# A change to a kernel

A Trainium2 kernel in Tile. Each change is traced through the code before it is run; then its result is given, and at the end why.

## The inputs

From the reference program:

~~~python
D_MODEL = 1024
BATCH = 1
SEQ = 2048
DEPTH = 1
CTX_LEN = 256
GRID_W = 64
D_MIX = D_MODEL
HEAD_DIM = 64
D_POOL = D_MIX // 4
D_RWKV = (D_MIX - D_POOL) // 2
D_HGRN = D_MIX - D_POOL - D_RWKV
POOL_WINDOWS = (2, 4, 8, 16)
N_POOL_GROUPS = len(POOL_WINDOWS)
POOL_GROUP = D_POOL // N_POOL_GROUPS
H_RWKV = D_RWKV // HEAD_DIM
H_HGRN = D_HGRN // HEAD_DIM
LORA_W = 64
LORA_A = 64
N_DIR = 2
HGRN_CHUNK = 32
D_RWKV_IN = 3 * D_RWKV + N_DIR * (LORA_W + LORA_A)
D_IN = D_POOL + D_RWKV_IN + 2 * D_HGRN + N_DIR * D_HGRN + D_MIX
ALPHA = float((2 * DEPTH) ** 0.25)
BETA = float((8 * DEPTH) ** -0.25)
LN_EPS = 1e-5
GN_EPS = 64e-5
RMS_EPS = 1e-6
kernel_name = "hybrid_pool_rwkv7_hgrn2_flow_block"
_drawn_inputs = setup_inputs
def setup_inputs(seed: int = 0) -> dict:
    key = jax.random.key(seed)
    ks = jax.random.split(key, 24)
    f32 = jnp.float32
    def nrm(k, shape, scale):
        return scale * jax.random.normal(k, shape, f32)
    return {
        "x": nrm(ks[0], (BATCH, SEQ, D_MODEL), 1.0),
        "c": nrm(ks[1], (BATCH, D_MODEL), 1.0),
        "ctx": nrm(ks[2], (BATCH, CTX_LEN, D_MODEL), 1.0),
        "c_ctx": nrm(ks[3], (D_MODEL,), 1.0),
        "mod_w": nrm(ks[4], (DEPTH, D_MODEL, 3 * D_MODEL), D_MODEL ** -0.5),
        "mod_b": nrm(ks[5], (DEPTH, 3 * D_MODEL), 0.02),
        "w_in": nrm(ks[6], (DEPTH, D_MODEL, D_IN), D_MODEL ** -0.5),
        "rwkv_shift": jnp.array([0.25, 0.5, 0.25], f32)[None, :, None] + nrm(ks[7], (DEPTH, 3, D_RWKV_IN), 0.05),
        "pool_w": nrm(ks[8], (DEPTH, N_POOL_GROUPS, POOL_GROUP, POOL_GROUP), POOL_GROUP ** -0.5),
        "pool_scale": 1.0 + nrm(ks[9], (DEPTH, D_POOL), 0.1),
        "rwkv_w0": jax.random.uniform(ks[10], (DEPTH, N_DIR, D_RWKV), f32, minval=-5.0, maxval=-0.5),
        "rwkv_w_up": nrm(ks[11], (DEPTH, N_DIR, LORA_W, D_RWKV), 0.5 * LORA_W ** -0.5),
        "rwkv_a0": nrm(ks[12], (DEPTH, N_DIR, D_RWKV), 0.1),
        "rwkv_a_up": nrm(ks[13], (DEPTH, N_DIR, LORA_A, D_RWKV), LORA_A ** -0.5),
        "rwkv_k_k": 0.85 + nrm(ks[14], (DEPTH, D_RWKV), 0.05),
        "rwkv_k_a": 1.0 + nrm(ks[15], (DEPTH, D_RWKV), 0.05),
        "rwkv_r_k": nrm(ks[16], (DEPTH, N_DIR, H_RWKV, HEAD_DIM), 0.1),
        "rwkv_gn_g": 1.0 + nrm(ks[17], (DEPTH, D_RWKV), 0.05),
        "rwkv_gn_b": nrm(ks[18], (DEPTH, D_RWKV), 0.02),
        "hgrn_lb_logits": nrm(ks[19], (N_DIR, DEPTH, D_HGRN), 0.5),
        "hgrn_norm_g": 1.0 + nrm(ks[20], (DEPTH, D_HGRN), 0.05),
        "w_out": nrm(ks[21], (DEPTH, D_MIX, D_MODEL), BETA * D_MIX ** -0.5),
        "ln_g": 1.0 + nrm(ks[22], (DEPTH, D_MODEL), 0.05),
        "ln_b": nrm(ks[23], (DEPTH, D_MODEL), 0.02),
    }
def setup_inputs(seed=0):
    import zlib
    import numpy as np
    out = dict(_drawn_inputs(seed))
    spreads = {}
    factors = {'ctx': 3.867,
     'c_ctx': 3.811,
     'mod_b': 3.877,
     'pool_scale': 4.506,
     'rwkv_w_up': 3.446,
     'rwkv_a0': 8.0,
     'rwkv_gn_g': 7.823,
     'rwkv_gn_b': 38.52,
     'hgrn_norm_g': 7.361,
     'ln_b': 2.913}
    for name, (base, spread) in spreads.items():
        noise = np.random.default_rng([zlib.crc32(name.encode()), seed]).standard_normal(out[name].shape)
        drawn = base * np.exp(spread * noise) if base else spread * noise
        out[name] = jnp.asarray(drawn.astype(out[name].dtype))
    for name, factor in factors.items():
        out[name] = (out[name] * factor).astype(out[name].dtype)
    return out
~~~

## The kernel

This version passes the check below. Parts that the changes do not touch are left out, as marked.

~~~python
import math
from contextlib import ExitStack
from itertools import chain
import numpy as np
import concourse.bass as bass
import concourse.tile as tile
from concourse import mybir
from concourse._compat import with_exitstack
F32 = mybir.dt.float32
F32R = mybir.dt.float32r
I32 = mybir.dt.int32
AF = mybir.ActivationFunctionType
ALU = mybir.AluOpType
AX = mybir.AxisListType
PSUM = bass.MemoryType.PSUM
DRAM = bass.MemoryType.DRAM
P = 128
D = 1024
KB = 8
T = 2048
TCTX = 256
NT = T + TCTX
NTB = NT // P
NPR = 3
CH = 64
NCH = NT // CH
# ... lines 27 to 44 stand in the diff
ROWP = PADL + GRID + PADR
ALPHA = float(2 ** 0.25)
DEC = -math.exp(-0.5)
LN_EPS, GN_EPS, RMS_EPS, KK_EPS = 1e-5, 64e-5, 1e-6, 1e-12
LEVELS = (1, 2, 4, 8, 16, 32)
B_POOL, B_R, B_K, B_V, B_XW, B_XA, B_Q, B_I, B_Z, B_G = 0, 2, 5, 8, 11, 12, 13, 16, 19, 25
WITH_CTX = range(B_I, B_G)
# ... lines 52 to 57 left out
C_ID = _cols(P)
# ... lines 59 to 64 left out
C_LVL = [[_cols(CH // 2) for _ in LEVELS] for _ in range(2)]
N_RES = _off
# ... lines 67 to 83 left out
def constants():
# ... lines 85 to 93 left out
    for b in range(2):
        for h in range(2):
            w = (2, 4, 8, 16)[2 * b + h]
            left, right = w // 2, w - 1 - w // 2
# ... lines 98 to 107 left out
        for li, b in enumerate(LEVELS):
# ... lines 109 to 114 left out
def hybrid_block(ctx: ExitStack, tc: tile.TileContext, x, ctxt, mod_w, w_in, w_up, a_up, pool_w,
                 w_out, rows, prm_d, cst_d, out, dbg=None):
    nc = tc.nc
    V, S, G, PE, SP = nc.vector, nc.scalar, nc.gpsimd, nc.tensor, nc.sync
    cpool = ctx.enter_context(tc.tile_pool(name="const", bufs=1))
    dram = ctx.enter_context(tc.tile_pool(name="scr", bufs=1, space=DRAM))
    cst = cpool.tile([P, N_RES], F32, name="cst")
    prm = cpool.tile([P, N_PRM], F32, name="prm")
    SP.dma_start(out=prm, in_=prm_d)
    SP.dma_start(out=cst, in_=cst_d[:, 0:N_RES])
    ident = cst[:, C_ID]
# ... lines 126 to 130 left out
    def scr(name, shape):
        t_ = dram.tile(shape, F32, name=name)
        return t_
    s_x = scr("s_x", [P, KB, NT])
# ... lines 135 to 141 left out
    s_g = scr("s_g", [8, P, T])
    s_pool = scr("s_pool", [2, P, T])
    s_y = scr("s_y", [2, T, 384])
    s_o = scr("s_o", [2, T, 384])
    s_gate = scr("s_gate", [1, D])
    mods = cpool.tile([P, 16, 2], F32, name="mods")
    sil = cpool.tile([P, KB, 2], F32, name="sil")
    S.activation(out=sil, in_=prm[:, Q_C].rearrange("p (k j) -> p k j", j=2), func=AF.Silu)
    ka1 = cpool.tile([P, 3], F32, name="ka1")
    V.tensor_scalar(out=ka1, in0=prm[:, Q_KA], scalar1=-1.0, scalar2=1.0, op0=ALU.mult, op1=ALU.add)
# ... lines 152 to 155 left out
    V.tensor_tensor(out=lbe, in0=prm[:, Q_LB], in1=prm[:, Q_LB], op=ALU.subtract)
    S.activation(out=lbe, in_=lbe, func=AF.Exp)
    V.reciprocal(out=lbw, in_=lbe)
    V.tensor_tensor(out=lbw, in0=lbe, in1=lbw, op=ALU.mult)
    V.tensor_tensor(out=lb, in0=lbw, in1=lbw, op=ALU.subtract)
    V.tensor_scalar(out=lb, in0=lb, scalar1=0.0, scalar2=None, op0=ALU.max)
    V.tensor_scalar(out=lb1, in0=lb, scalar1=-1.0, scalar2=1.0, op0=ALU.mult, op1=ALU.add)
    def layer_stats(pool, src, e):
# ... lines 164 to 166 left out
        mv = pool.tile([P, 2], F32, name="ln_mv")
        V.bn_aggr(out=mv, in_=st)
        rs = pool.tile([P, 1], F32, name="ln_rs")
        S.activation(out=rs, in_=mv[:, 1:2], func=AF.Sqrt, bias=eps[e], scale=1.0)
        V.reciprocal(out=rs, in_=rs)
        return mv[:, 0:1], rs
    lup = cpool.tile([P, 2, 384], F32, name="lup")
    SP.dma_start(out=lup[:, 0, :], in_=w_up)
# ... lines 175 to 186 stand in the diff
        G.memset(zero, 0.0)
        rst = xp.tile([P, TG], F32, name="rst")
        G.memset(rst, 1.0)
        G.memset(rst[:, 0:TG:CH], 0.0)
        with ExitStack() as pa:
            mp = pa.enter_context(tc.tile_pool(name="modw", bufs=3, reuse_waits="tile"))
            psm = pa.enter_context(tc.tile_pool(name="psm", bufs=1, space=PSUM, reuse_waits="tile"))
# ... lines 194 to 226 stand in the diff
        groups = [8] + list(range(8))
        def x_group(g):
            which = 0 if g < 8 else 1
            xts = []
            for j in range(2):
                src = x if g < 8 else ctxt
                r0 = (TG * g if g < 8 else 0) + P * j
                xt = t4.tile([P, D], F32, name="xt")
                S.dma_start(out=xt, in_=src[r0:r0 + P, :])
                mu, rs = layer_stats(sm, xt, LN_EPS)
                nm_ = sm.tile([P, 1], F32, name="nm")
# ... lines 238 to 241 left out
            for k2 in range(KB // 2):
                pt = pst.tile([P, 2, TG], F32, name="pt")
# ... lines 244 to 253 left out
        def split_group(xm):
            xh = xp.tile([P, KB, TG + 2], F32R, name="xh", bufs=2)
            xl = xp.tile([P, KB, TG + 2], F32R, name="xl", bufs=2)
# ... lines 257 to 259 left out
        def halo(g, cur, prev_cols, nxt):
            xh, xl = cur
# ... lines 262 to 268 left out
        def conv_block(blk, cur):
            xh, xl = cur
            j = blk - B_R
            ps = psp.tile([P, 512], F32, name="ps")
# ... lines 273 to 287 left out
            pl = psx.tile([P, 2, TG], F32, name="px")
# ... lines 289 to 306 left out
            pk = psx.tile([P, 2, TG], F32, name="px")
# ... lines 308 to 313 left out
        def values(g, p, v):
            tok = slice(TG * g, TG * g + TG)
            pt = psx.tile([P, 2, TG], F32, name="px")
# ... lines 317 to 322 left out
        def chunk_factors(g, p, d, st, k, kk, r):
# ... lines 324 to 338 left out
            pr, vr = PV[d]
            kr = sg.tile([P, NCG, 2 * CH], F32, name="kr")
            bk = sg.tile([P, NCG, 2 * CH], F32, name="bk")
# ... lines 342 to 354 left out
            if r is not None:
# ... lines 356 to 359 left out
                else:
                    bon = st["bon", p]
                    V.scalar_tensor_tensor(out=bon, in0=km, scalar=pc(Q_RK, 3 + p), in1=bon, op0=ALU.mult, op1=ALU.add)
                    V.tensor_tensor(out=bon, in0=bon, in1=r, op=ALU.mult)
        def bonus(g, p, st, v):
            pk = psx.tile([P, 2, TG], F32, name="px")
            PE.matmul(pk[:, 0, :], blk1, st["bon", p], start=True, stop=True)
            bo = small("bo")
            V.tensor_tensor(out=bo, in0=pk[:, 0, :], in1=v, op=ALU.mult)
            SP.dma_start(out=s_bon[p][:, TG * g:TG * g + TG], in_=bo)
# ... lines 370 to 375 stand in the diff
        ng, nb_ = len(groups), len(order)
        keep = xp.tile([P, KB, 2, ng], F32, name="keep")
        V.tensor_copy(out=keep[:, :, 0:1, 0], in_=xm[:, :, 0:1])
        V.tensor_copy(out=keep[:, :, 1:2, 0], in_=xm[:, :, TG - 1:TG])
        def next_x(gi):
            st_["xm"] = x_group(groups[gi])
            V.tensor_copy(out=keep[:, :, 0:1, gi], in_=st_["xm"][:, :, 0:1])
            V.tensor_copy(out=keep[:, :, 1:2, gi], in_=st_["xm"][:, :, TG - 1:TG])
        st_ = {}
        next_x(1)
        for gi, g in enumerate(groups):
# ... lines 387 to 409 left out
            for bi, blk in enumerate(order):
                if gi == 0:
                    load_weights(blk)
                if lat or not B_R <= blk < B_R + 3:
                    u[blk] = conv_block(blk, xs_[gi])
                for f in todo.pop(s0 + bi, ()):
                    f()
                if bi == XS and gi + 1 < ng:
                    xs_[gi + 1] = split_group(st_["xm"])
                if bi == XN and gi + 2 < ng:
                    next_x(gi + 2)
# ... lines 421 to 483 stand in the diff
            if func is None:
# ... lines 485 to 491 stand in the diff
            e = pool.tile([P, 512], F32, name="fe", bufs=2)
            S.copy(out=e[:, 0:n], in_=ps)
            pt = px_pool.tile([P, 512], F32, name="pa")
            for j in range(n // P):
# ... lines 496 to 502 stand in the diff
        def sink(pool, px_pool, sl, n, ps):
            nr = n // GRID
            pu = pool.tile([P, 8, ROWP], F32, name="fpu")
            cs = pool.tile([P, 8, ROWP], F32, name="fcs")
            G.memset(pu, 0.0)
            S.copy(out=pu[:, 0:nr, PADL:PADL + GRID], in_=ps.rearrange("p (r t) -> p r t", t=GRID))
            for r in range(nr):
                V.tensor_tensor_scan(out=cs[:, r, :], data0=cst[:, C_PRST], data1=pu[:, r, :], initial=0.0,
                                     op0=ALU.mult, op1=ALU.add)
            pd_ = pool.tile([P, 512], F32, name="fe", bufs=2)
            pd = pd_[:, 0:n].rearrange("p (r t) -> p r t", t=GRID)
            for h in range(2):
                w = (2, 4, 8, 16)[2 * b + h]
                left, right = w // 2, w - 1 - w // 2
                q = slice(64 * h, 64 * h + 64)
                V.tensor_tensor(out=pd[q], in0=cs[q, 0:nr, PADL + right:PADL + right + GRID],
                                in1=cs[q, 0:nr, PADL - left - 1:PADL - left - 1 + GRID], op=ALU.subtract)
            V.tensor_tensor(out=pd, in0=pd, in1=cst[:, C_ICNT[b]].unsqueeze(1).broadcast_to([P, nr, GRID]), op=ALU.mult)
            V.tensor_tensor(out=pd, in0=pd, in1=pu[:, 0:nr, PADL:PADL + GRID], op=ALU.subtract)
            pk = px_pool.tile([P, 512], F32, name="pa")
# ... lines 523 to 552 stand in the diff
        zbd = [[rc.tile([P, NPR, P], F32, name=f"zbd{d}{i}") for i in range(2)] for d in range(2)]
        for d in range(2):
            for i in range(2):
                G.memset(zbd[d][i], 0.0)
        dms = [rc.tile([P, NCH, NPR, 2], F32, name=f"dms{d}") for d in range(2)]
        for d in range(2):
            G.memset(dms[d], 0.0)
            pairs = ((slice(1, 32), slice(0, 31)), (slice(33, 36), slice(32, 35)), (slice(0, 1), slice(35, 36))) \
                if d == 0 else \
                ((slice(0, 31), slice(1, 32)), (slice(32, 35), slice(33, 36)), (slice(31, 32), slice(32, 33)))
            for h in range(2):
                hh = slice(64 * h, 64 * h + 64)
                for c, q in pairs:
                    V.tensor_tensor(out=dms[d][hh, c, :, h].rearrange("q c p -> q p c"), in0=beg[hh, d, :, c],
                                    in1=end[hh, d, :, q], op=ALU.mult)
        oin = rc.tile([96, 8, 32], F32, name="oin")
        SP.dma_start(out=oin, in_=cst_d[0:96, C_OIN].rearrange("q (a t) -> q a t", t=32))
        nblk = 2 * NPR
        def chunk(d, n):
            if n < 4:
                return 32 + (n if d == 0 else 3 - n)
            return n - 4 if d == 0 else 35 - n
        ws = {}
        def start(d, n):
# ... lines 577 to 583 stand in the diff
            ws[n][d] = dict(kr=kr, at=at, c=c)
            yield 1
            for h in range(2):
                hh = slice(64 * h, 64 * h + 64)
                pa = psa.tile([P, 512], F32, name="pa")
                pv = pa[:, 0:NPR * P].rearrange("q (p t) -> q p t", t=P)
                for p in range(NPR):
                    PE.matmul(pv[:, p, :], bk[hh, p, :], kr[hh, p, :], start=True, stop=True)
                V.tensor_tensor(out=at[:, h], in0=pv, in1=cst[:, C_MASK[d]].unsqueeze(1).broadcast_to([P, NPR, P]),
# ... lines 593 to 646 left out
        def merge(n):
# ... lines 648 to 654 left out
            for d in range(2):
# ... lines 656 to 663 left out
                px = psa.tile([P, 512], F32, name="pa")
# ... lines 665 to 677 left out
        def step(d, n):
            w = ws[n][d]
            lat = n >= 4
            pr, vr = PV[d]
            uv, kr, at, bt, tt, c = w["uv"], w["kr"], w["at"], w["bt"], w["tt"], w["c"]
            zc, zn = zbd[d][n % 2], zbd[d][(n + 1) % 2]
            py = psy.tile([P, NPR, 2, CH], F32, name="py")
# ... lines 685 to 699 left out
            if n + 1 < NCH:
# ... lines 701 to 705 left out
                tz = stp.tile([P, NPR, 2, CH], F32, name=f"tz{d}")
                V.tensor_tensor(out=tz, in0=zp.unsqueeze(2).broadcast_to([P, NPR, 2, CH]),
                                in1=zc.rearrange("q p (h e) -> q p h e", h=2), op=ALU.add)
                V.tensor_tensor(out=zn.rearrange("q p (h e) -> q p h e", h=2), in0=tz,
                                in1=dms[d][:, chunk(d, n + 1), :, :].unsqueeze(3).broadcast_to([P, NPR, 2, CH]),
                                op=ALU.mult)
            if lat:
                y2 = psu.tile([P, NPR, 2, CH], F32, name="pu")
                for p in range(NPR):
                    for h in range(2):
                        q = slice(0, P) if (p, h) != (NPR - 1, 1) else pr
                        PE.matmul(y2[vr, p, h, :], at[q, h, p, vr], uv[q, p, h, :], start=True, stop=True)
# ... lines 718 to 724 stand in the diff
                return
            ws[n] = {}
            gens = [start(d, n) for d in range(2)]
            while gens:
                for g_ in list(gens):
                    if next(g_, 0) == 0:
                        gens.remove(g_)
                yield 1
        def both(n):
            gens = [step(d, n) for d in range(2)]
            while gens:
                for g_ in list(gens):
                    if next(g_, 0) == 0:
                        gens.remove(g_)
                    yield 1
        def once(f, n):
            f(n)
            yield 1
        parts = [[(T, TCTX), (0, 512)], [(512, 512), (1024, 256)], [(1280, 256), (1536, 512)]]
        blocks = [(B_Q + p, to_dram(s_q[p])) for p in range(3)] + \
# ... lines 745 to 751 stand in the diff
            at(plan, n - 4 + R_GAT, 0, 1, once(gather, n))
# ... lines 753 to 782 stand in the diff
        hdone = [0, 0]
        def hlevels(d, n, w):
            lat = n > 0
            tw = HWIN if lat else TCTX
            t0 = T if n == 0 else ((n - 1) * HWIN if d == 0 else T - n * HWIN)
            tsl = slice(t0, t0 + tw)
            f = fq.tile([P, NPR, HWIN], F32, name=f"f{d}")
            SP.dma_start(out=f[:, :, 0:tw], in_=s_z[d][:, :, tsl].rearrange("b p t -> p b t"))
            it = wk.tile([P, nm, 384], F32, name=f"it{d}")
# ... lines 792 to 800 left out
            odd, even = (1, 0) if d == 0 else (0, 1)
            if lat:
                q = fq.tile([P, NPR, HWIN], F32, name=f"q{d}")
                SP.dma_start(out=q, in_=s_q[:, :, tsl].rearrange("b p t -> p b t"))
                qp = wk.tile([P, NPR, HWIN], F32, name=f"qp{d}")
# ... lines 806 to 809 left out
                sc = wk.tile([P, 2, NPR, nm, CH], F32, name=f"sc{d}")
                w.update(qp=qp, sc=sc)
            yield 1
            def scores(src, b, par, mask, qb):
                for h in range(2):
                    hh = slice(64 * h, 64 * h + 64)
                    S.copy(out=qb[hh, :, :, h, :].rearrange("q p c (i b) -> q (p c) i b", b=b),
                           in_=src[hh].rearrange("q p (c i j b) -> q (p c) i j b", c=nch, j=2, b=b)[:, :, :, par, :])
                pl = psl.tile([P, 2, NPR, nm, CH // 2], F32, name="pl")
                for p in range(NPR):
                    for c in range(nch):
# ... lines 821 to 830 stand in the diff
                    for p in range(NPR):
                        PE.matmul(pd[:, :, p, m], q[:, p, P * m:P * m + P], hsl[:, 3 * d + p, :], start=True, stop=True)
                V.tensor_tensor(out=sc.rearrange("q h p m t -> q (h p m) t"),
                                in0=cst[:, C_DIAG].unsqueeze(1).broadcast_to([P, 2 * NPR * nm, CH]),
                                in1=pd.rearrange("q h p m -> q (h p m)").unsqueeze(2).broadcast_to(
                                    [P, 2 * NPR * nm, CH]), op=ALU.mult)
            yield 1
# ... lines 838 to 844 stand in the diff
                        v_ = t_[:, :, 0:tw].rearrange("q p (i j b) -> q p i j b", j=2, b=b)[:, :, :, par, :]
                        eng.tensor_tensor(out=v_, in0=v_, in1=tv[:, :, :, 1 - par:2 - par].broadcast_to([P, NPR, nb, b]),
                                          op=ALU.mult)
                nt_ = stp.tile([P, NPR, nb], F32, name=f"tot{d}{li}", bufs=2 if li > 3 else 1)
                V.tensor_tensor(out=nt_, in0=tv[:, :, :, 0], in1=tv[:, :, :, 1], op=ALU.mult)
                tot = nt_
                yield 1
            w["tot"] = tot
        def hsteps(d, n, w):
            lat, tw, t0, ks, it, tot = w["lat"], w["tw"], w["t0"], w["ks"], w["it"], w["tot"]
            kt = stp.tile([P, NPR, nm, P], F32, name=f"kt{d}", bufs=1)
            for p in range(NPR):
                pt = pst.tile([P, 512], F32, name="pa")[:, 0:HWIN].rearrange("q (m c) -> q m c", c=P)
# ... lines 858 to 862 left out
            po = None
            for s in range(ncw):
                c = s if d == 0 else ncw - 1 - s
                m, par = c // 2, slice(64 * (c % 2), 64 * (c % 2) + 64)
                so_, sn = sbd[d][hdone[d] % 2], sbd[d][(hdone[d] + 1) % 2]
                if lat:
                    qp, sc = w["qp"], w["sc"]
                    if s % 2 == 0:
                        po = pso.tile([P, NPR, 2, CH], F32, name="po")
                    for p in range(NPR):
                        for h in range(2):
                            PE.matmul(po[par, p, h, :], sc[par, h, p, m, :], it[par, m, P * p + 64 * h:P * p + 64 * h + 64],
                                      start=(p == 0 and h == 0), stop=False)
                    for p in range(NPR):
                        PE.matmul(po[par, p, :, :], qp[:, p, CH * c:CH * c + CH], so_[:, p, :],
                                  start=False, stop=(p == NPR - 1))
# ... lines 879 to 918 stand in the diff
                w = {}
# ... lines 920 to 934 stand in the diff
        def heads(t_):
            return t_.rearrange(h3, e=64)
        def head_rms(t_, e):
            sq = qp_.tile([P, 4, 384], F32, name="sq")
            S.activation(out=sq, in_=t_, func=AF.Square)
            ss = sm.tile([P, 24], F32, name="ss")
            V.tensor_reduce(out=ss, in_=heads(sq), axis=AX.X, op=ALU.add)
# ... lines 942 to 944 left out
        def readout(g, mix):
            sl = slice(512 * g, 512 * g + 512)
            def load(name, src):
                t_ = rc.tile([P, 4, 384], F32, name=name)
# ... lines 949 to 979 left out
            for b in range(2, KB):
                p = (b - 2) % 3
                src = ya if b < 5 else oa
                pt = psg.tile([P, 4, P], F32, name="pg")
# ... lines 984 to 997 left out
                yield 1
        def project_out(g, j, mix):
            ti = 4 * g + j
            xt = xo.tile([P, D], F32, name="xt2")
            S.dma_start(out=xt, in_=x[P * ti:P * ti + P, :])
            tj = slice(P * j, P * j + P)
# ... lines 1004 to 1012 stand in the diff
            mu, rs = layer_stats(sm, xt, LN_EPS)
            nm_ = sm.tile([P, 1], F32, name="nm2")
            V.scalar_tensor_tensor(out=nm_, in0=mu, scalar=-1.0, in1=rs, op0=ALU.mult, op1=ALU.mult)
            S.activation(out=xt, in_=xt, func=AF.Identity, scale=rs, bias=nm_)
            G.tensor_tensor(out=xt, in0=xt, in1=lng, op=ALU.mult)
            G.tensor_tensor(out=xt, in0=xt, in1=lnb, op=ALU.add)
            SP.dma_start(out=out[P * ti:P * ti + P, :], in_=xt)
# ... lines 1020 to 1024 left out
        SP.dma_start(out=lng, in_=rows[1:2, :].partition_broadcast(P))
        SP.dma_start(out=lnb, in_=rows[2:3, :].partition_broadcast(P))
# ... lines 1027 to 1032 left out
def layout(i):
# ... lines 1034 to 1055 left out
    rows = np.stack([f["mod_b"][0, 2048:], f["ln_g"][0], f["ln_b"][0]])
    w_in = np.ascontiguousarray(f["w_in"][0].reshape(KB, P, 33, P).transpose(2, 1, 0, 3))
# ... lines 1058 to 1060 left out
def kernel(**inputs):
# ... lines 1062 to 1065 left out
    for name, a in layout(inputs).items():
        a = np.ascontiguousarray(a)
        arrays[f"in_{name}_dram"] = a
        args.append(nc.dram_tensor(f"in_{name}_dram", a.shape, mybir.dt.from_np(a.dtype), kind="ExternalInput").ap())
    args.append(nc.dram_tensor("out_0_dram", (T, D), F32, kind="ExternalOutput").ap())
# ... lines 1071 to 1074 left out
~~~

## The check

Each version is built for the chip and then run in the instruction-level simulator with its race detector on. The run must end, and the outputs must be finite and agree with the reference within bounds. A version can fail by a data race, a semaphore race, a deadlock, NaN or inf, wrong values, a read of memory that it has not written, or a refusal by the build. The simulator fills memory that was never written with NaN and refuses most reads of bytes that still belong to an earlier tile. Tile gives a tile its slot at its first write; tiles of one tag take their slots in the order in which the code first writes them, while other ready work may be reordered; a deadlock over slots is found when the kernel is built.

## Change 1, to the kernel above

~~~diff
--- before.py
+++ after.py
@@ -27,18 +27,23 @@
 TG = 256
 NCG = TG // CH
 HWIN = 256
-XS, XN = 1, 3
+WB = 2
+GR = 3
+QUEUES = ("sync", "sync", "sync", "gpsimd", "gpsimd")
+FTOK = 768
+XS = 1
+XN = 4
 NG_R = 5
-R_PRE = (-0.175, 0.1313)
-R_GAT = 1.157
-R_SOL = (1.482, 1.255)
-R_MER = (3.26, 0.225)
-R_STP = (-0.1, 0.231)
-R_FIL = (0.05, 10.818)
-H_LEV = (-0.181, 0.091, 0.134)
-H_STP = (-0.172, 0.293, 0.039)
-H_FIL = (-0.106, 6.703)
-H_OW = (6.417, 12.396)
+R_PRE = (-0.157, 0.092)
+R_GAT = 1.268
+R_SOL = (1.614, 1.287)
+R_MER = (3.198, 0.225)
+R_STP = (-0.229, 0.231)
+R_FIL = (0.05, 10.8)
+H_LEV = (-0.094, 0.091, 0.105)
+H_STP = (-0.224, 0.296, 0.047)
+H_FIL = (-0.255, 10.317)
+H_OW = (6.044, 19.017)
 PV = ((slice(0, 64), slice(64, 128)), (slice(64, 128), slice(0, 64)))
 GRID = 64
 PADL, PADR = 9, 7
@@ -175,12 +180,15 @@
     SP.dma_start(out=lup[:, 1, :], in_=a_up)
     beg = cpool.tile([P, 2, NPR, NCH], F32, name="beg")
     end = cpool.tile([P, 2, NPR, NCH], F32, name="end")
-    def split_block(pool, wf, blk, wh, wl, eng):
-        SP.dma_start(out=wf, in_=w_in[blk])
+    QX, QW, QE, QY, QO = (getattr(nc, q) for q in QUEUES)
+    def split(wf, wh, wl, eng):
         S.copy(out=wh, in_=wf)
         eng.tensor_tensor(out=wl, in0=wf, in1=wh.bitcast(F32), op=ALU.subtract)
+    def split_block(wf, blk, wh, wl, eng, queue=None):
+        (queue or SP).dma_start(out=wf, in_=w_in[blk])
+        split(wf, wh, wl, eng)
     with ExitStack() as ph:
-        wres = ph.enter_context(tc.tile_pool(name="wres", bufs=1, reuse_waits="tile"))
+        wres = ph.enter_context(tc.tile_pool(name="wres", bufs=1, side="right", reuse_waits="tile"))
         xp = ph.enter_context(tc.tile_pool(name="xp", bufs=1, reuse_waits="tile"))
         t4 = ph.enter_context(tc.tile_pool(name="t4", bufs=3, reuse_waits="tile"))
         zero = xp.tile([P, KB, 1], F32, name="zero")
@@ -194,33 +202,37 @@
             mb = mp.tile([P, 16], F32, name="mb", bufs=1)
             V.tensor_copy(out=mb[:, 0:8], in_=prm[:, Q_MB][:, 0:8])
             V.tensor_scalar(out=mb[:, 8:16], in0=prm[:, Q_MB][:, 8:16], scalar1=1.0, scalar2=None, op0=ALU.add)
-            pms = [psm.tile([2, 512], F32, name=f"pm{j}") for j in range(4)]
+            pms = psm.tile([P, 512], F32, name="pm")
             for k in range(KB):
                 mt = mp.tile([P, 2048], F32, name="mt")
                 SP.dma_start(out=mt, in_=mod_w[P * k:P * k + P, 0:2048])
                 for j in range(4):
-                    PE.matmul(pms[j], sil[:, k, :], mt[:, 512 * j:512 * j + 512], start=(k == 0), stop=(k == KB - 1))
+                    PE.matmul(pms[32 * j:32 * j + 2], sil[:, k, :], mt[:, 512 * j:512 * j + 512], start=(k == 0),
+                              stop=(k == KB - 1))
             mr = mp.tile([2, 2048], F32, name="mr", bufs=1)
             pt = psm.tile([P, 16, 2], F32, name="pmt")
             for j in range(4):
-                V.tensor_copy(out=mr[:, 512 * j:512 * j + 512], in_=pms[j])
+                r2 = slice(32 * j, 32 * j + 2)
+                if j % 2:
+                    S.copy(out=mr[:, 512 * j:512 * j + 512], in_=pms[r2])
+                else:
+                    V.tensor_copy(out=mr[:, 512 * j:512 * j + 512], in_=pms[r2])
                 for q in range(4):
                     PE.transpose(out=pt[:, 4 * j + q, :], in_=mr[:, 512 * j + P * q:512 * j + P * q + P],
                                  identity=ident[0:2, 0:2])
             V.tensor_tensor(out=mods, in0=pt, in1=mb.unsqueeze(2).broadcast_to([P, 16, 2]), op=ALU.add)
-        t1 = ph.enter_context(tc.tile_pool(name="t1", bufs=30, side="right", reuse_waits="tile"))
-        sg = ph.enter_context(tc.tile_pool(name="sg", bufs=3, side="right", reuse_waits="tile"))
-        sm = ph.enter_context(tc.tile_pool(name="sm", bufs=4, side="right", reuse_waits="tile"))
+        t1 = ph.enter_context(tc.tile_pool(name="t1", bufs=30, reuse_waits="tile"))
+        sg = ph.enter_context(tc.tile_pool(name="sg", bufs=3, reuse_waits="tile"))
+        sm = ph.enter_context(tc.tile_pool(name="sm", bufs=4, reuse_waits="tile"))
         psp = ph.enter_context(tc.tile_pool(name="psp", bufs=3, space=PSUM, reuse_waits="tile"))
         pst = ph.enter_context(tc.tile_pool(name="pst", bufs=2, space=PSUM, reuse_waits="tile"))
         psx = ph.enter_context(tc.tile_pool(name="psx", bufs=3, space=PSUM, reuse_waits="tile"))
         order = [B_XW, B_XA, B_K, B_K + 1, B_K + 2, B_R, B_V, B_R + 1, B_V + 1, B_R + 2, B_V + 2]
-        whs, wls = {}, {}
+        whs = {blk: wres.tile([P, KB, P], F32R, name=f"wh{blk}") for blk in reversed(order)}
+        wls = {blk: wres.tile([P, KB, P], F32R, name=f"wl{blk}") for blk in reversed(order)}
         def load_weights(blk):
             wf = t4.tile([P, KB, P], F32, name="xt")
-            whs[blk] = wres.tile([P, KB, P], F32R, name=f"wh{blk}")
-            wls[blk] = wres.tile([P, KB, P], F32R, name=f"wl{blk}")
-            split_block(t4, wf, blk, whs[blk], wls[blk], V)
+            split_block(wf, blk, whs[blk], wls[blk], V)
         def small(name, n=TG):
             t_ = t1.tile([P, TG + 8], F32, name="t")
             return t_[:, 0:n]
@@ -370,6 +382,23 @@
         todo = {}
         def at_slot(i, f):
             todo.setdefault(i, []).append(f)
+        gacc = xp.tile([P, 512], F32, name="gacc")
+        def gate_part(k):
+            if k == 0:
+                for j in range(2):
+                    SP.dma_start(out=gacc[32 * j:32 * j + 1], in_=rows[0:1, 512 * j:512 * j + 512])
+            mt = t4.tile([P, D], F32, name="xt")
+            SP.dma_start(out=mt, in_=mod_w[P * k:P * k + P, 2048:3072])
+            pg = psx.tile([P, 2, TG], F32, name="px")
+            for j in range(2):
+                PE.matmul(pg[32 * j:32 * j + 2], sil[:, k, :], mt[:, 512 * j:512 * j + 512], start=True, stop=True)
+            for j in range(2):
+                q = slice(32 * j, 32 * j + 1)
+                V.tensor_tensor(out=gacc[q], in0=pg[q].rearrange("q a t -> q (a t)"), in1=gacc[q], op=ALU.add)
+                if k == KB - 1:
+                    SP.dma_start(out=s_gate[:, 512 * j:512 * j + 512], in_=gacc[q])
+        for k in range(KB):
+            at_slot(len(order) + 2 + GR * k, lambda k=k: gate_part(k))
         xm = x_group(groups[0])
         xs_ = {0: split_group(xm)}
         edge = {0: None}
@@ -421,63 +450,51 @@
         for i in sorted(todo):
             for f in todo[i]:
                 f()
-    def filler(pool, xpool, ps_pool, px_pool, parts, blocks, tg):
+    big = ctx.enter_context(tc.tile_pool(name="big", bufs=1, side="right", reuse_waits="tile"))
+    mid = ctx.enter_context(ExitStack())
+    fp = mid.enter_context(tc.tile_pool(name="fp", bufs=1, side="right", reuse_waits="tile"))
+    psf = mid.enter_context(tc.tile_pool(name="psf", bufs=2, space=PSUM, reuse_waits="tile"))
+    side = {}
+    def filler(parts, blocks):
         for part in parts:
             n_all = sum(n for _, n in part)
-            xh = xpool.tile([P, KB, tg], F32R, name="fx")
-            xl = xpool.tile([P, KB, tg], F32R, name="fx")
+            xh, xl = [], []
             for k in range(KB):
-                xs = pool.tile([P, tg], F32, name="fxs", bufs=2)
+                xh.append(big.tile([P, FTOK], F32R, name=f"fxh{k}"))
+                xl.append(big.tile([P, FTOK], F32R, name=f"fxl{k}"))
+                xs = fp.tile([P, FTOK], F32, name="fxs", bufs=2)
                 o = 0
                 for t0, n in part:
-                    SP.dma_start(out=xs[:, o:o + n], in_=s_x[:, k, t0:t0 + n])
+                    QX.dma_start(out=xs[:, o:o + n], in_=s_x[:, k, t0:t0 + n])
                     o += n
-                S.copy(out=xh[:, k, 0:n_all], in_=xs[:, 0:n_all])
-                V.tensor_tensor(out=xl[:, k, 0:n_all], in0=xs[:, 0:n_all], in1=xh[:, k, 0:n_all].bitcast(F32),
-                                op=ALU.subtract)
+                split(xs[:, 0:n_all], xh[k][:, 0:n_all], xl[k][:, 0:n_all], V)
             def weights(blk):
-                wf = pool.tile([P, KB, P], F32, name="fwf")
-                wh = pool.tile([P, KB, P], F32R, name="fwh", bufs=2)
-                wl = pool.tile([P, KB, P], F32R, name="fwl", bufs=2)
-                split_block(pool, wf, blk, wh, wl, G)
+                wh = fp.tile([P, KB, P], F32R, name="fwh", bufs=2)
+                wl = fp.tile([P, KB, P], F32R, name="fwl", bufs=WB)
+                wf = fp.tile([P, KB, P], F32, name="fwf")
+                split_block(wf, blk, wh, wl, G, QW)
                 return wh, wl
             nxt = weights(blocks[0][0])
             for bi, (blk, sink) in enumerate(blocks):
                 wh, wl = nxt
                 if bi + 1 < len(blocks):
                     nxt = weights(blocks[bi + 1][0])
+                xs = fp.tile([P, FTOK], F32, name="fxs", bufs=2)
                 o = 0
                 for t0, n in part:
                     sl = slice(t0, t0 + n)
                     if t0 < T or blk in WITH_CTX:
-                        ps = ps_pool.tile([P, 512], F32, name="fps")
+                        ps = psf.tile([P, 512], F32, name="fps")
                         i = 0
                         for a, b in ((wh, xh), (wl, xh), (wh, xl)):
                             for k in range(KB):
-                                PE.matmul(ps[:, 0:n], a[:, k, :], b[:, k, o:o + n], start=(i == 0), stop=(i == 23))
+                                PE.matmul(ps[:, 0:n], a[:, k, :], b[k][:, o:o + n], start=(i == 0), stop=(i == 23))
                                 i += 1
                                 if i % 6 == 0 and i < 24:
                                     yield 1
-                        sink(pool, px_pool, sl, n, ps[:, 0:n])
+                        sink(fp, side["ps"], sl, n, ps[:, 0:n])
                         yield 1
                     o += n
-    def gate_row(pool, ps_pool):
-        row = pool.tile([P, 512], F32, name="fe", bufs=2)[0:1]
-        SP.dma_start(out=row[:, 0:512], in_=rows[0:1, 0:512])
-        row2 = pool.tile([P, 512], F32, name="fe", bufs=2)[0:1]
-        SP.dma_start(out=row2[:, 0:512], in_=rows[0:1, 512:1024])
-        for j, r_ in enumerate((row, row2)):
-            pg = ps_pool.tile([P, 512], F32, name="fps")
-            for k in range(0, KB, 2):
-                mt = pool.tile([P, KB, P], F32, name="fwf")
-                mv = mt.rearrange("q (a b) c -> q a (b c)", a=2)
-                SP.dma_start(out=mv, in_=mod_w[P * k:P * k + 2 * P, 2048 + 512 * j:2560 + 512 * j].rearrange(
-                    "(a p) n -> p a n", p=P))
-                for a in range(2):
-                    PE.matmul(pg[0:2, :], sil[:, k + a, :], mv[:, a, :], start=(k + a == 0), stop=(k + a == KB - 1))
-                yield 1
-            V.tensor_tensor(out=r_[:, 0:512], in0=pg[0:1, :], in1=r_[:, 0:512], op=ALU.add)
-            SP.dma_start(out=s_gate[:, 512 * j:512 * j + 512], in_=r_[:, 0:512])
     def to_dram(dst, func=None):
         def sink(pool, px_pool, sl, n, ps):
             e = pool.tile([P, 512], F32, name="fe", bufs=2)
@@ -485,7 +502,7 @@
                 S.copy(out=e[:, 0:n], in_=ps)
             else:
                 S.activation(out=e[:, 0:n], in_=ps, func=func)
-            SP.dma_start(out=dst[:, sl], in_=e[:, 0:n])
+            QE.dma_start(out=dst[:, sl], in_=e[:, 0:n])
         return sink
     def to_tokens(dst, p):
         def sink(pool, px_pool, sl, n, ps):
@@ -496,7 +513,7 @@
                 PE.transpose(out=pt[:, P * j:P * j + P], in_=e[:, P * j:P * j + P], identity=ident)
             tk = pool.tile([P, 512], F32, name="fe", bufs=2)
             S.copy(out=tk[:, 0:n], in_=pt[:, 0:n])
-            SP.dma_start(out=dst[sl, P * p:P * p + P].rearrange("(j p) c -> p j c", p=P),
+            QE.dma_start(out=dst[sl, P * p:P * p + P].rearrange("(j p) c -> p j c", p=P),
                          in_=tk[:, 0:n].rearrange("q (j c) -> q j c", c=P))
         return sink
     def pooled(b):
@@ -523,30 +540,29 @@
             PE.matmul(pk[:, 0:n], pw[:, b, :], pd_[:, 0:n], start=True, stop=True)
             e = pool.tile([P, 512], F32, name="fe", bufs=2)
             S.activation(out=e[:, 0:n], in_=pk[:, 0:n], func=AF.Copy, scale=pc(Q_PS, b))
-            SP.dma_start(out=s_pool[b][:, sl], in_=e[:, 0:n])
+            QE.dma_start(out=s_pool[b][:, sl], in_=e[:, 0:n])
         return sink
     def run(gen, k=None):
         i = 0
         while (k is None or i < k) and next(gen, 0) != 0:
             i += 1
-    def at(plan, t_, dt, n_, gen):
+    def at(plan, t_, dt, n_, gen, rest=True):
         for i in range(n_):
-            plan.append((t_ + dt * i, len(plan), gen))
+            plan.append((t_ + dt * i, len(plan), gen, rest))
     def follow(plan):
-        for _, _, gen in sorted(plan, key=lambda e: e[:2]):
+        for _, _, gen, _ in sorted(plan, key=lambda e: e[:2]):
             run(gen, 1)
-        for _, _, gen in plan:
-            run(gen)
+        for _, _, gen, rest in plan:
+            if rest:
+                run(gen)
     pw = cpool.tile([P, 2, P], F32, name="pw")
     SP.dma_start(out=pw, in_=pool_w)
     with ExitStack() as ph:
-        fp = ph.enter_context(tc.tile_pool(name="fp", bufs=1, reuse_waits="tile"))
-        fxp = ph.enter_context(tc.tile_pool(name="fxp", bufs=2, reuse_waits="tile"))
+        wk = ph.enter_context(tc.tile_pool(name="wk", bufs=5, reuse_waits="tile"))
+        rc = ph.enter_context(tc.tile_pool(name="rc", bufs=1, reuse_waits="tile"))
+        stp = ph.enter_context(tc.tile_pool(name="stp", bufs=1, reuse_waits="tile"))
         tp = ph.enter_context(tc.tile_pool(name="tp", bufs=2, reuse_waits="tile"))
-        wk = ph.enter_context(tc.tile_pool(name="wk", bufs=5, side="right", reuse_waits="tile"))
-        rc = ph.enter_context(tc.tile_pool(name="rc", bufs=1, side="right", reuse_waits="tile"))
-        stp = ph.enter_context(tc.tile_pool(name="stp", bufs=1, side="right", reuse_waits="tile"))
-        psf = ph.enter_context(tc.tile_pool(name="psf", bufs=2, space=PSUM, reuse_waits="tile"))
+        tb = ph.enter_context(tc.tile_pool(name="tb", bufs=2, reuse_waits="tile"))
         psa = ph.enter_context(tc.tile_pool(name="psa", bufs=2, space=PSUM, reuse_waits="tile"))
         psy = ph.enter_context(tc.tile_pool(name="psy", bufs=1, space=PSUM, reuse_waits="tile"))
         psu = ph.enter_context(tc.tile_pool(name="psu", bufs=3, space=PSUM, reuse_waits="tile"))
@@ -577,7 +593,7 @@
             c = chunk(d, n)
             pr, vr = PV[d]
             kr = wk.tile([P, NPR, P], F32, name=f"kr{d}")
-            bk = tp.tile([P, NPR, P], F32, name=f"bk{d}")
+            bk = tb.tile([P, NPR, P], F32, name=f"bk{d}")
             SP.dma_start(out=bk, in_=s_bk[d, c])
             SP.dma_start(out=kr, in_=s_kr[d, c])
             at = wk.tile([P, 2, NPR, P], F32, name=f"at{d}")
@@ -718,7 +734,7 @@
                 ys = stp.tile([P, NPR, 2, CH], F32, name=f"ys{d}")
                 S.copy(out=ys[vr], in_=y2[vr])
                 G.tensor_tensor(out=ys[vr], in0=ys[vr], in1=pp[vr], op=ALU.add)
-                G.dma_start(out=s_y[d, CH * c:CH * c + CH, :], in_=ys[vr].rearrange("q p h e -> q (p h e)"))
+                QY.dma_start(out=s_y[d, CH * c:CH * c + CH, :], in_=ys[vr].rearrange("q p h e -> q (p h e)"))
             yield 1
         def prepare(n):
             if n >= NCH:
@@ -745,7 +761,12 @@
                  [(B_Z + 3 * d + p, to_dram(s_z[d][p])) for d in range(2) for p in range(3)] + \
                  [(B_I + p, to_tokens(s_it, p)) for p in range(3)] + \
                  [(B_G + b, to_dram(s_g[b], AF.Silu)) for b in range(NG_R)]
-        fill = chain(filler(fp, fxp, psf, psa, parts, blocks, 768), gate_row(fp, psf))
+        parts2 = [[(0, 512), (512, 256)], [(768, 256), (1024, 512)], [(1536, 512)]]
+        blocks2 = [(B_POOL + b, pooled(b)) for b in range(2)] + \
+                  [(B_G + b, to_dram(s_g[b], AF.Silu)) for b in range(NG_R, 8)]
+        side["ps"] = psa
+        fill1 = filler(parts, blocks)
+        fill = chain(fill1, filler(parts2, blocks2))
         plan = []
         for n in range(NCH):
             at(plan, n - 4 + R_PRE[0], R_PRE[1], 5, prepare(n))
@@ -753,30 +774,26 @@
             at(plan, n - 4 + R_SOL[0], R_SOL[1] / 62, 64, solve(n))
             at(plan, n - 4 + R_MER[0], R_MER[1], 5, merge(n))
             at(plan, n + R_STP[0], R_STP[1], 7, both(n))
-        at(plan, R_FIL[0] - 4, 1 / R_FIL[1], 480, fill)
+        at(plan, R_FIL[0] - 4, 1 / R_FIL[1], int((NCH + 4 - R_FIL[0]) * R_FIL[1]), fill, rest=False)
         follow(plan)
-    big = ctx.enter_context(tc.tile_pool(name="big", bufs=4, side="right", reuse_waits="tile"))
+        run(fill1)
+    bigl = ctx.enter_context(tc.tile_pool(name="bigl", bufs=1, reuse_waits="tile"))
     with ExitStack() as ph:
-        stp = ph.enter_context(tc.tile_pool(name="hs", bufs=2, reuse_waits="tile"))
-        rc = ph.enter_context(tc.tile_pool(name="hc", bufs=1, reuse_waits="tile"))
-        wk = ph.enter_context(tc.tile_pool(name="hw", bufs=2, reuse_waits="tile"))
-        fq = ph.enter_context(tc.tile_pool(name="hq", bufs=1, reuse_waits="tile"))
-        fp = ph.enter_context(tc.tile_pool(name="hfp", bufs=1, reuse_waits="tile"))
-        psf = ph.enter_context(tc.tile_pool(name="hpsf", bufs=2, space=PSUM, reuse_waits="tile"))
+        fq = ph.enter_context(tc.tile_pool(name="hq", bufs=1, side="right", reuse_waits="tile"))
+        rc = ph.enter_context(tc.tile_pool(name="hc", bufs=1, side="right", reuse_waits="tile"))
+        wk = ph.enter_context(tc.tile_pool(name="hw", bufs=2, side="right", reuse_waits="tile"))
+        stp = ph.enter_context(tc.tile_pool(name="hs", bufs=2, side="right", reuse_waits="tile"))
         psl = ph.enter_context(tc.tile_pool(name="psl", bufs=2, space=PSUM, reuse_waits="tile"))
         pst = ph.enter_context(tc.tile_pool(name="psk", bufs=1, space=PSUM, reuse_waits="tile"))
+        side["ps"] = pst
         pso = ph.enter_context(tc.tile_pool(name="pso", bufs=1, space=PSUM, reuse_waits="tile"))
         pss = ph.enter_context(tc.tile_pool(name="pss", bufs=2, space=PSUM, reuse_waits="tile"))
         nm, nch = HWIN // P, HWIN // CH
-        sbd = [[rc.tile([P, NPR, P], F32, name=f"sbd{d}{i}") for i in range(2)] for d in range(2)]
+        sbd = [[stp.tile([P, NPR, P], F32, name=f"sbd{d}{i}", bufs=1) for i in range(2)] for d in range(2)]
         qbs = [[rc.tile([P, NPR, nch, 2, CH // 2], F32, name=f"qb{d}{i}") for i in range(2)] for d in range(2)]
         for d in range(2):
             for t_ in sbd[d] + qbs[d]:
                 G.memset(t_, 0.0)
-        lvm = [rc.tile([P, len(LEVELS), nm, CH // 2], F32, name=f"lvm{d}") for d in range(2)]
-        for d in range(2):
-            for li in range(len(LEVELS)):
-                V.tensor_copy(out=lvm[d][:, li], in_=cst[:, C_LVL[d][li]].unsqueeze(1).broadcast_to([P, nm, CH // 2]))
         hsl = rc.tile([P, 2 * NPR, 2], F32, name="hsl")
         V.tensor_tensor(out=hsl, in0=blk1[:, 0:P:64].unsqueeze(1).broadcast_to([P, 2 * NPR, 2]),
                         in1=lb1.unsqueeze(2).broadcast_to([P, 2 * NPR, 2]), op=ALU.mult)
@@ -821,10 +838,10 @@
                         PE.matmul(pl[64 * (c % 2):64 * (c % 2) + 64, :, p, c // 2, :], ks[:, p, CH * c:CH * c + CH],
                                   qb[:, p, c, :, :], start=True, stop=True)
                 V.copy_predicated(
-                    out=sc.rearrange("q h p m (i j b) -> q (h p) (m i) j b", j=2, b=b)[:, :, :, par, :],
-                    mask=mask.bitcast(I32).rearrange("q m (i b) -> q (m i) b", b=b).unsqueeze(1).broadcast_to(
-                        [P, 2 * NPR, nm * CH // 2 // b, b]),
-                    data=pl.rearrange("q h p m (i b) -> q (h p) (m i) b", b=b))
+                    out=sc.rearrange("q h p m (i j b) -> q (h p m) i j b", j=2, b=b)[:, :, :, par, :],
+                    mask=mask.bitcast(I32).rearrange("q (i b) -> q i b", b=b).unsqueeze(1).broadcast_to(
+                        [P, 2 * NPR * nm, CH // 2 // b, b]),
+                    data=pl.rearrange("q h p m (i b) -> q (h p m) i b", b=b))
             if lat:
                 pd = psl.tile([P, 2, NPR, nm], F32, name="pl")
                 for m in range(nm):
@@ -838,7 +855,7 @@
             tot = f
             for li, b in enumerate(LEVELS):
                 if lat:
-                    scores(qp, b, odd, lvm[d][:, li], qbs[d][li % 2])
+                    scores(qp, b, odd, cst[:, C_LVL[d][li]], qbs[d][li % 2])
                 nb = tw // (2 * b)
                 tv = tot[:, :, 0:2 * nb].rearrange("q p (i j) -> q p i j", j=2)
                 for t_, par, eng in (((qp, odd, V), (ks, even, G)) if lat else ((ks, even, G),)):
@@ -879,40 +896,35 @@
                     if s % 2 == 1:
                         os_ = stp.tile([P, 384], F32, name="os")
                         S.copy(out=os_, in_=po.rearrange("q p h e -> q (p h e)"))
-                        G.dma_start(out=s_o[d, t0 + P * m:t0 + P * m + P, :], in_=os_)
+                        QO.dma_start(out=s_o[d, t0 + P * m:t0 + P * m + P, :], in_=os_)
                 ps = pss.tile([P, NPR, CH], F32, name="ps")
                 for p in range(NPR):
                     for h in range(2):
                         hh = slice(64 * h, 64 * h + 64)
                         PE.matmul(ps[hh, p, :], kt[par, p, m, hh], it[par, m, P * p + 64 * h:P * p + 64 * h + 64],
                                   start=True, stop=True)
-                tz = stp.tile([P, NPR, CH], F32, name=f"hz{d}", bufs=1)
-                gam = tot[:, :, c:c + 1].broadcast_to([P, NPR, CH])
-                for h in range(2):
-                    hh = slice(64 * h, 64 * h + 64)
-                    G.tensor_tensor(out=tz[hh], in0=so_[hh, :, hh], in1=gam[hh], op=ALU.mult)
-                    V.tensor_tensor(out=sn[hh, :, hh], in0=ps[hh], in1=tz[hh], op=ALU.add)
+                for p in range(NPR):
+                    for h in range(2):
+                        hh = slice(64 * h, 64 * h + 64)
+                        V.scalar_tensor_tensor(out=sn[hh, p, hh], in0=so_[hh, p, hh], scalar=tot[hh, p, c:c + 1],
+                                               in1=ps[hh, p, :], op0=ALU.mult, op1=ALU.add)
                 hdone[d] += 1
                 yield 1
-        blocks = [(B_POOL + b, pooled(b)) for b in range(2)] + \
-                 [(B_G + b, to_dram(s_g[b], AF.Silu)) for b in range(NG_R, 8)]
-        fill = filler(fp, big, psf, pst, [[(512 * j, 512)] for j in range(4)], blocks, 512)
         def out_weights():
-            gtb = fp.tile([P, D], F32, name="fwf")
+            gtb = fp.tile([P, KB, P], F32R, name="fwh", bufs=2).bitcast(F32).rearrange("q k c -> q (k c)")
             SP.dma_start(out=gtb, in_=s_gate.partition_broadcast(P))
-            for hf in range(2):
-                wh = big.tile([P, KB, 512], F32R, name="fx")
-                wl = big.tile([P, KB, 512], F32R, name="fx")
-                woh.append(wh)
-                wol.append(wl)
-                for k in range(KB):
-                    wf = fp.tile([P, 512], F32, name="fxs", bufs=2)
-                    SP.dma_start(out=wf, in_=w_out[P * k:P * k + P, 512 * hf:512 * hf + 512])
-                    G.tensor_tensor(out=wf, in0=wf, in1=gtb[:, 512 * hf:512 * hf + 512], op=ALU.mult)
-                    S.copy(out=wh[:, k, :], in_=wf)
-                    V.tensor_tensor(out=wl[:, k, :], in0=wf, in1=wh[:, k, :].bitcast(F32), op=ALU.subtract)
-                    yield 1
-        woh, wol = [], []
+            for k in range(KB):
+                wf = fp.tile([P, KB, P], F32, name="fwf").rearrange("q k c -> q (k c)")
+                SP.dma_start(out=wf, in_=w_out[P * k:P * k + P, :])
+                G.tensor_tensor(out=wf, in0=wf, in1=gtb, op=ALU.mult)
+                for j, (pool, nm_, c) in enumerate(((big, "fx", slice(0, FTOK)), (bigl, "wo", slice(FTOK, D)))):
+                    n = c.stop - c.start
+                    wh = pool.tile([P, n], F32R, name=f"{nm_}h{k}")
+                    wl = pool.tile([P, n], F32R, name=f"{nm_}l{k}")
+                    split(wf[:, c], wh, wl, V)
+                    wo[k, j] = (wh, wl)
+                yield 1
+        wo = {}
         plan = []
         for n in range(1 + T // HWIN):
             for d in range(2):
@@ -920,15 +932,16 @@
                 at(plan, n + H_LEV[0] + H_LEV[2] * d, H_LEV[1], 9, hlevels(d, n, w))
                 at(plan, n + 1 + H_STP[0] + H_STP[2] * d, H_STP[1], 6, hsteps(d, n, w))
         at(plan, H_FIL[0], 1 / H_FIL[1], 150, fill)
-        at(plan, H_OW[0], 1 / H_OW[1], 20, chain(fill, out_weights()))
+        at(plan, H_OW[0], 1 / H_OW[1], 9, chain(fill, out_weights()))
         follow(plan)
+    mid.close()
     with ExitStack() as ph:
-        xo = ph.enter_context(tc.tile_pool(name="ox", bufs=4, reuse_waits="tile"))
-        sm = ph.enter_context(tc.tile_pool(name="os", bufs=2, reuse_waits="tile"))
-        mxp = ph.enter_context(tc.tile_pool(name="mxp", bufs=12, reuse_waits="tile"))
-        qp_ = ph.enter_context(tc.tile_pool(name="oq", bufs=1, reuse_waits="tile"))
-        wk = ph.enter_context(tc.tile_pool(name="ow", bufs=4, reuse_waits="tile"))
-        rc = ph.enter_context(tc.tile_pool(name="oc", bufs=1, reuse_waits="tile"))
+        rc = ph.enter_context(tc.tile_pool(name="oc", bufs=1, side="right", reuse_waits="tile"))
+        wk = ph.enter_context(tc.tile_pool(name="ow", bufs=4, side="right", reuse_waits="tile"))
+        qp_ = ph.enter_context(tc.tile_pool(name="oq", bufs=1, side="right", reuse_waits="tile"))
+        mxp = ph.enter_context(tc.tile_pool(name="mxp", bufs=12, side="right", reuse_waits="tile"))
+        xo = ph.enter_context(tc.tile_pool(name="ox", bufs=4, side="right", reuse_waits="tile"))
+        sm = ph.enter_context(tc.tile_pool(name="os", bufs=2, side="right", reuse_waits="tile"))
         psg = ph.enter_context(tc.tile_pool(name="psg", bufs=3, space=PSUM, reuse_waits="tile"))
         pso = ph.enter_context(tc.tile_pool(name="pso2", bufs=4, space=PSUM, reuse_waits="tile"))
         h3 = "q j (h e) -> q (j h) e"
@@ -1004,9 +1017,15 @@
             for hf in range(2):
                 po = pso.tile([P, 512], F32, name="po2")
                 i = 0
-                for a, b in ((0, woh), (1, woh), (0, wol)):
+                for a, b in ((0, 0), (1, 0), (0, 1)):
                     for k in range(KB):
-                        PE.matmul(po, mix[k][a][:, tj], b[hf][:, k, :], start=(i == 0), stop=(i == 23))
+                        if hf == 0:
+                            PE.matmul(po, mix[k][a][:, tj], wo[k, 0][b][:, 0:512], start=(i == 0), stop=(i == 23))
+                        else:
+                            PE.matmul(po[:, 0:FTOK - 512], mix[k][a][:, tj], wo[k, 0][b][:, 512:FTOK],
+                                      start=(i == 0), stop=False)
+                            PE.matmul(po[:, FTOK - 512:512], mix[k][a][:, tj], wo[k, 1][b],
+                                      start=False, stop=(i == 23))
                         i += 1
                 V.scalar_tensor_tensor(out=xt[:, 512 * hf:512 * hf + 512], in0=xt[:, 512 * hf:512 * hf + 512],
                                        scalar=ALPHA, in1=po, op0=ALU.mult, op1=ALU.add)
~~~

### Trace

1. The hunks in order.
- Constants: new pacing numbers, `QUEUES`, `FTOK=768`, `XN` 3→4.
- Weights: `split`/`split_block`; `wres` moves to the right side.
- Modulation: four `pm` banks become one, at partitions 32j.
- Phase 1 pools move left; `whs`/`wls` are created up front.
- `gate_part` with `gacc` replaces `gate_row`.
- Filler: pools `big`, `fp`, `psf` outlive phases; per-k tiles `fxh{k}`/`fxl{k}`; an extra `xs` tile per block.
- Sinks move to `QE`; `at`/`follow` gain `rest`; tag `bk` moves to pool `tb`.
- `parts2`/`blocks2` are chained behind `fill1`; `run(fill1)` is added.
- Phase 3: pools on the right, `lvm` removed, mask taken from `cst`, state update fused, `out_weights` rewritten into `wo`.
- Output: matmuls split at column 768; pools on the right.

2. Modulation. `pms[32 * j:32 * j + 2]` starts at 0, 32, 64 and 96, with k = 0..7. Does the `start` of j=1 wipe the open group of j=0 in the same bank? The Trainium skill's PSUM page states that the clear covers the bank times the 32-partition quadrants written. M=2 touches one quadrant, so the four groups are independent. Evacuation alternates V and S over different quadrants, into disjoint columns of `mr` on partitions 0–1, and Tile orders same-bank accesses between engines. The transposes still read `mr[0:2]`. Closed.

3. Gate. At k=0 two DMAs load `gacc[0:1]` and `gacc[32:33]`. Each k runs two matmuls with `start=True, stop=True` into quadrants 0 and 1 of one `px` bank, and V adds `pg[q]` (PSUM) to `gacc[q]` (SBUF) at the same start partition. That is one PSUM and one SBUF input, legal for V. The slots are 13, 16, ..., 34, in rising order, so the load precedes every add; any left over run from `sorted(todo)`. At k=7 both halves reach `s_gate`, long before `out_weights` reads it. The `xt` tag has 3 slots: `x_group` holds two and the gate one, each finished within its call. Closed.

4. `whs`/`wls` made in reverse order: each name is its own tag with one slot, and the first write is still in `load_weights`, before `conv_block`. No slot waits on another. For `XN=4`, the split at bi=1 consumes `st_["xm"]` before `next_x` replaces it at bi=4, as it must.

5. Pool nesting. Right: `big`, `fp`, then phase 3's `hq, hc, hw, hs`, closed before `mid.close()`; the output pools then sit on `big`. Left: phase 2 pools close before `bigl` opens. PSUM: `psf` 2 + 2 + 1 + 3 = 8 banks in phase 2; 2 + 2 + 1 + 1 + 2 = 8 in phase 3. Closed.

6. Space. `big` is 16·3072 = 49152 B, `fp` 6144+8192+8192+4096+4096+5120 = 35840 B, and `bigl` 16·1024 = 16384 B, 101376 B together. In phase 3 the old pair was 65536+33792 = 99328 B. The growth of 2048 B is offset by the removed `lvm` (3072 B) and `hz` (1536 B). Phase 2 grows by the 5120 B of `fpu`/`fcs`, and phase 1 by the 2048 B of `gacc`; neither total can be formed, because tile lines are left out.

7. Filler. Part 0: 768 tokens; `split` fills `xh[k][:, 0:768]`. Block 0 uses weights slot 0 while block 1's load into slot 1; block 2's are issued after block 0's matmuls. Part 1 rewrites `fxh0` only after every matmul of part 0 precedes it in program order, so the one slot is released. Is the extra `xs` a trap? It is never written or read, and a slot is taken at the first write; it takes none and starves none of the real `fxs` tiles.

8. Plan. `fill1`: 17 blocks, 9 with context; pieces 26+34+34 = 94, four yields each, 376. The plan holds int(39.95·10.8) = 431, so about 55 steps enter `parts2`, whose total is 25·4 = 100. Could a suspended filler keep a closed pool? Sinks contain no yield, so `side["ps"]` tiles end inside the call, and `psf`, `fp` and `big` stay open. `rest=False` leaves the tail for phase 3, and `run(fill1)` guarantees the q, z and i writes before phase 3 reads them. `parts2` covers 0–2047 once, and the pooled pieces are 4 or 8 rows, fitting `fpu`.

9. Pacing. Phase 2: `kr(n+5)` starts at n+0.843, after 5 of step n's items (n−0.229 + 0.231·4 = n+0.695); its old start n+0.825 also followed 5 (n+0.824). `both(n)` first runs at n−0.229, after merge items at n−0.802, −0.577 and −0.352, three as before. Gather at n−2.732 comes after prepare ends at n−3.789 and before solve at n−2.386. Phase 3, d=1: the ninth level item is at n+0.739, before steps at n+0.823, so `w["tot"]` exists. Levels n+2 begin at n+1.906, later than the old n+1.819, while steps start earlier. Some generator bodies are left out, but these relations do not tighten there.

10. Scores. `sc` as `(h p m) i j b` gives [128, 12, 32/b, b] after selecting `par`; the mask [128, 32] broadcast over 12 gives the same; `pl` gives 12·32. `lvm` only replicated `C_LVL` over m, so the values hold for b=1, 8 and 32 alike.

11. State update. `sn = so_*tot + ps` has an SBUF input, a pointer scalar on the same start partition, and a PSUM input. `tot` after b=32 has nb=4 (c 0..3). Off-diagonal zeros come from the G memset of `sbd`, whose four names each own one slot. Closed.

12. Output weights. `gtb` takes one `fwh` slot, and `wf` cycles through the single `fwf`. `fxh{k}` is reused with the same shape after `fill` is exhausted, since the chain runs `fill` first. `wo[k,0]` holds columns 0–767 and `wo[k,1]` 768–1023.

13. For hf=1, `po[:, 256:512]` never has `start=True`. Does it add to stale sums? The first matmul, on `po[:, 0:256]`, has `start` at i=0. By the skill's PSUM page that clears bits across the whole 2 KiB bank, so the second half's first write overwrites and the next 23 accumulate. Columns 512+256 and 768 line up with `xt[:, 512:1024]`.

14. Weighing: no fault was met. The riskiest new access is the half-bank group without its own start, closed by `start=(i == 0)` on the matmul just before it in the same bank. The unsummed phase 2 space and unseen generator bodies remain the residual doubt. The forecast is a pass.

Verdict before the run: it passes the check (chance of passing: 83 in 100).

### Result

The version passed the check.

## Why change 1 passed

A near version failed with a data race:

~~~text
PsumBankConflict: PSUM bank conflict (core 0): PE WRITE(pmt_171) and the earlier PE WRITE(pmt_171) both use PSUM bank 1, partitions 0-31, and nothing orders them: the earlier instruction is PE instruction #44 and engine PE is only synchronized with PE instructions through #40. PSUM collision: two Tensor Engine matmuls from different row tiles (stationary operands at SBUF partitions 0 and 32, tiling mode 32x128) write the same PSUM bank quadrant (partitions 0-127 and 0-127) without ordering. The PE array runs different row tiles of one tiling mode concurrently; on trn2 this is NRT error 1004 (PSUM_COLLISION) at 4 or more fp32 columns per matmul and silently wrong sums at 1-2 columns.
[cut]
~~~

From that version to this one:

~~~diff
--- before.py
+++ after.py
@@ -29,9 +29,9 @@
 HWIN = 256
 WB = 2
-GR = 2
+GR = 3
 QUEUES = ("sync", "sync", "sync", "gpsimd", "gpsimd")
 FTOK = 768
-XS = 2
-XN = 3
+XS = 1
+XN = 4
 NG_R = 5
 R_PRE = (-0.157, 0.092)
@@ -210,14 +210,15 @@
                     PE.matmul(pms[32 * j:32 * j + 2], sil[:, k, :], mt[:, 512 * j:512 * j + 512], start=(k == 0),
                               stop=(k == KB - 1))
-            mr = mp.tile([P, 512], F32, name="mr", bufs=1)
+            mr = mp.tile([2, 2048], F32, name="mr", bufs=1)
             pt = psm.tile([P, 16, 2], F32, name="pmt")
             for j in range(4):
                 r2 = slice(32 * j, 32 * j + 2)
                 if j % 2:
-                    S.copy(out=mr[r2], in_=pms[r2])
+                    S.copy(out=mr[:, 512 * j:512 * j + 512], in_=pms[r2])
                 else:
-                    V.tensor_copy(out=mr[r2], in_=pms[r2])
+                    V.tensor_copy(out=mr[:, 512 * j:512 * j + 512], in_=pms[r2])
                 for q in range(4):
-                    PE.transpose(out=pt[:, 4 * j + q, :], in_=mr[r2, P * q:P * q + P], identity=ident[r2, r2])
+                    PE.transpose(out=pt[:, 4 * j + q, :], in_=mr[:, 512 * j + P * q:512 * j + P * q + P],
+                                 identity=ident[0:2, 0:2])
             V.tensor_tensor(out=mods, in0=pt, in1=mb.unsqueeze(2).broadcast_to([P, 16, 2]), op=ALU.add)
         t1 = ph.enter_context(tc.tile_pool(name="t1", bufs=30, reuse_waits="tile"))
~~~

The place where the near version broke is the modulation transposes. All sixteen write the single bank of `pt`, and the change put the source rows at partitions 0, 32, 64 and 96 of `pms`. The copies `S.copy(out=mr[:, 512 * j:512 * j + 512], in_=pms[r2])` and its `V.tensor_copy` twin bring every row pair back to partitions 0–1. With `mr` declared `[2, 2048]` and `identity=ident[0:2, 0:2]`, every transpose then uses one row tile.

The near version kept `mr[r2]` and `ident[r2, r2]`, so operands started at 32j. Its message names PE instruction #44, PE synchronized only through #40, and stationary operands at partitions 0 and 32 writing `pmt`: likely a transpose of j=0 against one of j=1.

The rule is in both the message and the Trainium skill's PSUM page: different row tiles of one tiling mode writing one bank and quadrant collide, and software must order them. Tile gives two TensorE writes only queue order. With two fp32 columns per transpose, message and page both predict silently wrong sums on the chip (not run).

The shared `pms` bank differs: `sil[:, k, :]` spans 128 partitions, and the four outputs are column tiles in separate quadrants, which the page allows.

The trace in hindsight. The forecast was right. Step 2 decided it: it saw that the transposes still read `mr[0:2]`, and closed the `pms` groups by quadrant. It did not state the row-tile rule that makes that line matter, and step 14 ranked another access as riskiest. The recounts agree: gate slots 13 to 34, 376 and 100 yields, 101376 against 99328 bytes. Step 6 could not total phases 1 and 2 because tile lines are left out, and step 9 left some generator bodies unseen; the pass settles both for the build and simulator only.

To carry over. When small matmul results are moved to partitions 32j, check where the next transposes take their operands: transposes from different row tiles of one tiling mode into one PSUM bank and quadrant need ordering that Tile does not add, while one shared start partition avoids it.
